# S5 state-space layer with GLU, sliding-window attention and squared-ReLU MLP

A Trainium2 kernel in Tile, and a series of changes to it. Each change is traced through the code, then its result is given.

The kernel runs an S5 state-space layer in two halves of 64 groups, then a gated projection, a squared-ReLU MLP, attention over 256 tokens and a second squared-ReLU MLP. SBUF is laid out by an `Arena` that hands out fixed word ranges inside slot tiles and refuses any range that is still in `live`; `Scope` and `Ring` rotate through such ranges. PSUM is one pool, `ps`, with 8 one-bank slots, and every `bank()` call competes for them. Generators interleave the stages so that TensorE, VectorE, ScalarE and GpSimd work at once, and in attention the tuples in `HS` give the tick of each stage for the two token tiles of a head group. Tile orders all reads and writes of the same bytes by data dependence, and `issue_after` adds edges where the order of issue matters.

## The inputs

The reference program's inputs, by name, type and shape:

~~~text
x: float32 [1, 256, 2048]
positions: int32 [1, 256]
s5_norm: float32 [1, 2048]
s5_a_re: float32 [1, 2, 128, 64]
s5_a_im: float32 [1, 2, 128, 64]
s5_log_step: float32 [1, 2, 128]
s5_b_re: float32 [1, 2, 128, 64, 16]
s5_b_im: float32 [1, 2, 128, 64, 16]
s5_c_re: float32 [1, 2, 128, 16, 64]
s5_c_im: float32 [1, 2, 128, 16, 64]
s5_d: float32 [1, 2048]
s5_w_glu_a: float32 [1, 2048, 2048]
s5_w_glu_b: float32 [1, 2048, 2048]
attn_norm: float32 [1, 2048]
attn_w_qkv: float32 [1, 2048, 2560]
attn_q_gain: float32 [1, 64]
attn_k_gain: float32 [1, 64]
attn_sink: float32 [1, 32]
attn_w_o: float32 [1, 2048, 2048]
mlp_norm: float32 [2, 2048]
mlp_w_up: float32 [2, 2048, 8192]
mlp_w_down: float32 [2, 8192, 2048]
~~~

## The kernel

This version passes the check below. Parts that the changes do not touch are left out, as marked.

~~~python
import math
from contextlib import ExitStack
import numpy as np
import concourse.bass as bass
import concourse.tile as tile
from concourse import mybir
from concourse.masks import make_identity
F32 = mybir.dt.float32
F32R = mybir.dt.float32r
I32 = mybir.dt.int32
AF = mybir.ActivationFunctionType
ALU = mybir.AluOpType
AX = mybir.AxisListType
P = 128
D = 2048
L = 256
FF = 8192
G = 128
T = 4
NC = L // T
KT = D // P
EPS = 1e-6
KQ = ((0, 1, 2, 3), (0, 1, 2, 3))
NEG = -1e30
HS = ((0, 5, 6, 7, 12, 13, 14, 15, 16), (1, 9, 10, 11, 19, 20, 21, 22, 23))
OT = 0.2
PF, EE, ER = 1, 6, 0.3
SB, SC = 0, 1
EK = {1: 7, 3: 6, 5: 5, 6: 4}
GM, GL, GA, GC = 1, 2, 3, 6
WP = range(9, 33)
QH = ("v", "vv", "vv", "v") + ("vv", "g") * 8
UH = ("vv", "vv", "gggg", "vv", "vv")
OH = ("v",) * 16
class Arena:
    def __init__(self, pool, bounds):
        self.pool, self.live = pool, {}
        self.slots = [[lo, hi, None, None] for lo, hi in zip(bounds, bounds[1:])]
    def get(self, name, shape, dtype=F32, top=False, at=None, lo=0):
        size = -(-int(np.prod(shape)) // 32) * 32
        kind = F32R if dtype == F32R else F32
        fits = []
        for s in self.slots:
            regs = sorted(r for r in self.live.values() if s[0] <= r[0] < s[1])
            if regs and s[2] != kind:
                continue
            end = max(s[0], lo)
            for a, b in regs + [(s[1], s[1])]:
                if at is not None:
                    if end <= at and at + size <= a:
                        fits.append((s, at))
                elif a - end >= size:
                    fits.append((s, a - size if top else end))
                end = max(end, b)
        assert fits and name not in self.live, (name, size, at, self.live)
        s, at = fits[-1 if top else 0]
        if s[2] != kind:
            tag = "slot%d" % s[0]
            s[2], s[3] = kind, self.pool.tile([P, s[1] - s[0]], kind, name=tag, tag=tag)
        self.live[name] = (at, at + size)
        at -= s[0]
        v = s[3][:, at:at + int(np.prod(shape))]
        if dtype != kind:
            v = v.bitcast(dtype)
        if len(shape) > 1:
            ax = "abcdef"[:len(shape)]
            v = v.rearrange("p (%s) -> p %s" % (" ".join(ax), " ".join(ax)), **dict(zip(ax, shape)))
        return v
    def free(self, *names):
        for n in names:
            for k in [k for k in self.live if k == n or k.startswith(n + "#")]:
                del self.live[k]
    def ring(self, name, n, shape, dtype=F32, at=None, lo=0):
        size = -(-int(np.prod(shape)) // 32) * 32
        return Ring([self.get("%s#%d" % (name, i), shape, dtype, at=None if at is None else at + i * size, lo=lo)
                     for i in range(n)])
class Ring:
    def __init__(self, tiles):
        self.tiles, self.i = tiles, -1
    def next(self):
        self.i = (self.i + 1) % len(self.tiles)
        return self.tiles[self.i]
class Scope:
    def __init__(self, ar, name, bufs, lo=0):
        self.ar, self.name, self.bufs, self.rings, self.lo = ar, name, bufs, {}, lo
    def reserve(self, name, n, dtype=F32, bufs=None):
        if name not in self.rings:
            self.rings[name] = self.ar.ring(self.name + "." + name, bufs or self.bufs, [n],
                                            F32R if dtype == F32R else F32, lo=self.lo)
    def tile(self, shape, dtype, name, bufs=None):
        n = int(np.prod(shape[1:]))
        self.reserve(name, n, dtype, bufs)
        t = self.rings[name].next()[:, :n]
        if dtype not in (F32, F32R):
            t = t.bitcast(dtype)
        if len(shape) > 2:
            ax = "abcdef"[:len(shape) - 1]
            t = t.rearrange("p (%s) -> p %s" % (" ".join(ax), " ".join(ax)), **dict(zip(ax, shape[1:])))
        return t
    def close(self):
        for n in self.rings:
            self.ar.free(self.name + "." + n)
def interleave(main, *others):
    others = [[g, r, 0.0] for g, r in others]
    for _ in main:
        for o in list(others):
            o[2] += o[1]
            while o[2] >= 1:
                o[2] -= 1
                if next(o[0], o) is o:
                    others.remove(o)
                    break
    for o in others:
        for _ in o[0]:
            pass
def later(g, n):
    for _ in range(n):
        yield
    yield from g
def steps(g, n):
    for _ in range(n):
        next(g, None)
def early(g, n):
    for _ in range(3 * n):
        yield next(g, None)
def drain(g):
    for _ in g:
        pass
class Kernel:
    def __init__(self, ctx, tc, d):
        self.ctx, self.tc, self.nc, self.d = ctx, tc, tc.nc, d
        nc = tc.nc
        self.const = ctx.enter_context(tc.tile_pool(name="const", bufs=1))
        self.ps = ctx.enter_context(tc.tile_pool(name="ps", bufs=8, space=bass.MemoryType.PSUM))
        self.small = ctx.enter_context(tc.tile_pool(name="small", bufs=2))
        self.ident = self.const.tile([P, P], F32, name="ident")
        make_identity(nc, self.ident)
        self.ones = self.const.tile([P, P], F32, name="ones")
        nc.vector.memset(self.ones, 1.0)
        self.ar = Arena(self.const, [0, 7168, 13312, 15360, 19456, 23552, 31744, 39936, 44032, 48128, 49664, 52224])
    def bank(self):
        return self.ps.tile([P, 512], F32, name="bank")
    def rsqrt_steps(self, y, v, n):
        e = self.nc.vector
        hv = self.small.tile([P, n], F32, name="rs_h")
        t = self.small.tile([P, n], F32, name="rs_t")
        e.tensor_scalar(y.bitcast(I32), v.bitcast(I32), -0.5, 1597463007.0, op0=ALU.mult, op1=ALU.add)
        e.tensor_scalar_mul(hv, v, -0.5)
        for _ in range(3):
            if n == 1:
                e.scalar_tensor_tensor(t, y, y[:, 0:1], hv, op0=ALU.mult, op1=ALU.mult)
            else:
                e.tensor_mul(t, y, y)
                e.tensor_mul(t, t, hv)
            yield
            self.rs = e.scalar_tensor_tensor(y, t, 1.5, y, op0=ALU.add, op1=ALU.mult)
            yield
    def rsqrt(self, y, v, n):
        drain(self.rsqrt_steps(y, v, n))
    def exp_steps(self, out, x, n, pool, r, res=None):
        v = self.nc.vector
        k = pool.tile([P, n], F32, name="ex_k")
        e = pool.tile([P, n], I32, name="ex_e")
        xc = pool.tile([P, n], F32, name="ex_x")
# ... lines 165 to 184 left out
    def sincos_steps(self, s, c, x, n, pool, k=None):
        nc, v = self.nc, self.nc.vector
        k = pool.tile([P, n], F32, name="sc_k") if k is None else k
        r = pool.tile([P, n], F32, name="sc_r")
        h = pool.tile([P, n], F32, name="sc_h")
# ... lines 190 to 204 left out
        yield
        nc.scalar.activation(h, r, AF.Sin, scale=0.5)
        yield
        v.scalar_tensor_tensor(h, h, -2.0, h, op0=ALU.mult, op1=ALU.mult)
        yield
        v.tensor_scalar_add(c, h, 1.0)
        yield
    def sincos(self, *a):
        drain(self.sincos_steps(*a))
    def cmul(self, e, o, a, b, t):
        e.tensor_mul(t[0], a[0], b[0])
        e.tensor_mul(t[1], a[1], b[1])
        e.tensor_sub(o[0], t[0], t[1])
        e.tensor_mul(t[0], a[0], b[1])
        e.tensor_mul(t[1], a[1], b[0])
        e.tensor_add(o[1], t[0], t[1])
    def s5_setup(self):
        nc, d, ar = self.nc, self.d, self.ar
        v, g, a, pe = nc.vector, nc.gpsimd, nc.scalar, nc.tensor
        prm = ar.get("prm", [3, G], at=45568)
        nc.sync.dma_start(prm, d["prm"])
        xc = ar.get("xc", [2, 32, T, 16], at=0)
        for h in range(2):
            nc.sync.dma_start(xc[:, h], d["xc"][:, h])
        gn = ar.get("gn", [2, 512], at=13312)
        dd = ar.get("dd", [P], at=4096)
        nc.scalar.dma_start(dd, d["dd"])
        nc.scalar.dma_start(gn, d["gn"])
        self.irep = ar.get("irep", [48], at=48128)
        nc.scalar.dma_start(self.irep, d["irep"])
        self.u = [ar.get("u%d" % h, [32, 2, NC], at=(39936, 19456)[h]) for h in range(2)]
        self.tab = ar.get("tab", [3, T, G], at=44032)
        self.ta = ar.get("ta", [2, 2 * T, G], at=49664)
        u2 = [ar.get("u2%d" % h, [32, 2, T * 16], at=(15360, 27648)[h]) for h in range(2)]
        sq = ar.get("sq", [64, 16], at=14336)
        tp = Scope(ar, "st", 1, 45952)
        tb = Scope(ar, "sb", 1, 23552)
        rstd = self.small.tile([P, T], F32, name="rstd")
        def norm():
            ss = tp.tile([P, 2, T], F32, name="ss")
            for h in range(2):
                for t in range(T):
                    a.activation(sq[:, :32], xc[:, h, :, t, :], AF.Square, accum_out=ss[:, h, t:t + 1])
                yield
            sps = self.bank()
            for h in range(2):
                pe.matmul(sps[:, :T], lhsT=dd, rhs=ss[:, h], start=(h == 0), stop=(h == 1))
            ms = tp.tile([P, T], F32, name="ms")
            v.tensor_scalar(ms, sps[:, :T], 1.0 / D, EPS, op0=ALU.mult, op1=ALU.add)
            for h in range(2):
                gb = gn[:, h].rearrange("p (g o c) -> p g o c", g=32, o=1).broadcast_to([P, 32, T, 16])
                g.tensor_mul(xc[:, h], xc[:, h], gb)
            self.ms = ms
        def scale(h):
            for t in range(T):
                xb = xc[:, h, :, t, :].rearrange("p g (o c) -> p g o c", o=1).broadcast_to([P, 32, 2, 16])
                o = u2[h].rearrange("p g x (t c) -> p g x t c", t=T)[:, :, :, T - 1 - t, :]
                a.mul(o, xb, rstd[:, t:t + 1])
                yield
        def utrans(h):
            for i in range(0, 32, 4):
                yield
                b = self.bank()
                for j in range(4):
                    pe.transpose(b[:, j * P:(j + 1) * P], u2[h][:, i + j].rearrange("p x c -> p (x c)"), self.ident)
                a.copy(self.u[h][:, i:i + 4].rearrange("p g r c -> p (g r c)"), b)
        def u_scale():
            with self.tc.issue_after(self.evac.ins):
                drain(scale(1))
            ar.free("xc")
        def u_trans(h):
            drain(utrans(h))
            ar.free("u2%d" % h)
        def tables():
            are, aim, lst = prm[:, 0], prm[:, 1], prm[:, 2]
            tb4 = self.bank().rearrange("p (k g) -> p k g", k=4)
            mag, xr, xi, sn, cs = (tp.tile([P, G], F32, name=n) for n in ("mag", "xr", "xi", "sn", "cs"))
            step = tb4[:, 0]
            lam = self.lam = tb.tile([P, 2, 5, G], F32, name="lam")
            t2 = self.t2 = tb.tile([P, 2, 5, G], F32, name="t2")
            yield from self.exp_steps(xr, lst, G, tp, tb4[:, 1], step)
            v.tensor_mul(xi, aim, step)
            v.tensor_mul(xr, are, step)
            yield
            yield from self.sincos_steps(sn, cs, xi, G, tp, tb4[:, 2])
            yield from self.exp_steps(mag, xr, G, tp, tb4[:, 3])
            v.memset(lam[:, 0, 0], 1.0)
            v.memset(lam[:, 1, 0], 0.0)
            v.tensor_mul(lam[:, 0, 1], mag, cs)
            v.tensor_mul(lam[:, 1, 1], mag, sn)
        def powers():
            lam, t2 = self.lam, self.t2
            for o, x, n in ((2, 1, 1), (3, 1, 2)):
                ov, av = lam[:, :, o:o + n], lam[:, :, x:x + n]
                br, bi = (lam[:, i:i + 1, x + n - 1:x + n].broadcast_to([P, 2, n, G]) for i in range(2))
                tv = t2[:, :, 0:n]
                v.tensor_mul(ov, av, br)
                v.tensor_mul(tv, av, bi)
                v.tensor_sub(ov[:, 0], ov[:, 0], tv[:, 1])
                v.tensor_add(ov[:, 1], ov[:, 1], tv[:, 0])
            H = P // 2
            tab = self.tab
            for lo in (0, H):
                s = slice(lo, lo + H)
                lr = lam[s, 0, 1:T + 1][:, ::-1] if lo else lam[s, 0, 1:T + 1]
                li = lam[s, 1, 1:T + 1][:, ::-1] if lo else lam[s, 1, 1:T + 1]
                a.copy(tab[s, 1], lr)
                v.scalar_tensor_tensor(tab[s, 0], lr, -1.0, li, op0=ALU.mult, op1=ALU.subtract)
                v.tensor_sub(tab[s, 2], li, lr)
            tabp = [self.bank()[:, :n * T * H].rearrange("p (k t g) -> p k t g", k=n, t=T) for n in (2, 1)]
            a.copy(tabp[0], tab[:, :2, :, :H])
            a.copy(tabp[1], tab[:, 2:, :, :H])
            self.tabp = [tabp[0][:, 0], tabp[0][:, 1], tabp[1][:, 0]]
            lb = self.lb = self.bank().rearrange("p (r q g) -> p r q g", r=2, q=2)
            for r, q, i, sg in ((0, 0, 0, 1.0), (0, 1, 1, 1.0), (1, 0, 1, -1.0), (1, 1, 0, 1.0)):
                a.mul(lb[:, r, q], lam[:, i, 4], sg)
        interleave(tables(), (later(norm(), 12), 0.5))
        drain(self.rsqrt_steps(rstd, self.ms, T))
        drain(scale(0))
        with self.tc.issue_after(self.rs.ins):
            powers()
        ar.free("sq", "gn", "dd")
        def out_tables():
            H = P // 2
            are, aim = prm[:, 0], prm[:, 1]
            lam, t2 = self.lam, self.t2
            t0, t1 = t2[:, 0, 0], t2[:, 1, 0]
            den, nr = (tp.tile([P, G], F32, name=n) for n in ("step", "mag"))
            f = tb.tile([P, 2, G], F32, name="f")
            g.tensor_mul(t0, are, are)
            g.tensor_mul(t1, aim, aim)
            g.tensor_add(den, t0, t1)
            v.reciprocal(den, den)
            g.tensor_scalar_add(nr, lam[:, 0, 1], -1.0)
            ni = lam[:, 1, 1]
            g.tensor_mul(t0, nr, are)
            g.tensor_mul(t1, ni, aim)
            g.tensor_add(t0, t0, t1)
            g.tensor_mul(f[:, 0], t0, den)
            g.tensor_mul(t0, ni, are)
            g.tensor_mul(t1, nr, aim)
            g.tensor_sub(t0, t0, t1)
            g.tensor_mul(f[:, 1], t0, den)
            yield
            fl = tb.tile([P, 2, T, G], F32, name="fl")
            fb = [f[:, i:i + 1].broadcast_to([P, T, G]) for i in range(2)]
            self.cmul(g, (fl[:, 0], fl[:, 1]), (lam[:, 0, :T], lam[:, 1, :T]), fb, (t2[:, 0, :T], t2[:, 1, :T]))
            yield
            ta = self.ta
            for dr in range(2):
                s = slice(dr * H, (dr + 1) * H)
                fr, fi = (fl[s, i] if dr == 0 else fl[s, i, ::-1] for i in range(2))
                for k, x, src, sg in ((0, 0, fr, 1.0), (0, 1, fi, -1.0), (1, 0, fi, -1.0), (1, 1, fr, -1.0)):
                    a.mul(ta[x * H:(x + 1) * H, k, dr * T:(dr + 1) * T], src, sg)
                    yield
        self.u_trans = u_trans
        return out_tables, u_scale, (tp, tb)
    def s5_a(self, h):
        nc, d = self.nc, self.d
        v, g, a, pe = nc.vector, nc.gpsimd, nc.scalar, nc.tensor
        H = P // 2
        e = v if h == 0 else g
        u, tab = self.u[h], self.tab
        def statein(b, pin):
            for i in range(0, 8, 4):
                bk = self.bank()
                for j in range(4):
                    gl = b * 8 + i + j
                    for ri in range(2):
                        for dr in range(2):
                            uu = u[:, gl // 2, gl % 2, :] if dr == 0 else u[:, gl // 2, gl % 2, ::-1]
                            c = (4 * ri + j) * NC
                            pe.matmul(bk[dr * H:(dr + 1) * H, c:c + NC],
                                      lhsT=pin[i // 4][:, j, ri, dr * H:(dr + 1) * H], rhs=uu, start=True, stop=True)
                o = self.states(h, b)[:, :, :, i:i + 4]
                bv = bk.rearrange("p (r g k) -> p k r g", r=2, g=4)
                if h == 0 and i:
                    v.tensor_copy(o, bv)
                else:
                    self.evac = a.copy(o, bv)
        prev = None
        for b in range(8):
            g0 = h * 64 + b * 8
            bc = self.r_bca.next()
            nc.sync.dma_start(bc, d["bca"][h * 8 + b])
            bs = self.r_bs.next()
            g.tensor_add(bs, bc[:, 0], bc[:, 1])
            q = self.r_q.next()
            for k, src in ((0, bc[:, 1]), (1, bs), (2, bc[:, 0])):
                tb = self.tabp[k][:, :, g0:g0 + 8] if h == 0 else tab[:, k, :, g0:g0 + 8]
                tb = tb.rearrange("p t (g o) -> p g t o", o=1).broadcast_to([P, 8, T, 16])
                sb = src.rearrange("p g (o c) -> p g o c", o=1).broadcast_to([P, 8, T, 16])
                e.tensor_mul(q[:, :, k], tb, sb)
                yield
            pin = [self.r_pin.next(), None]
            for i in range(0, 8, 2):
                if i == 4:
                    if prev is not None:
                        if b == 1:
                            self.u_trans(h)
                            self.st.append(self.ar.get("st%d" % h, [NC, 2, 64], at=(31744, 23552)[h]))
                        statein(*prev)
                        yield
                    pin[1] = self.r_pin.next()
                bk = self.bank()
                for j in range(2):
                    qf = q[:, i + j].rearrange("p k t c -> p (k t c)")
                    for ri in range(2):
                        pe.transpose(bk[:, (2 * j + ri) * P:(2 * j + ri + 1) * P], qf[:, ri * H:ri * H + P], self.ident)
                po = pin[i // 4][:, i % 4:i % 4 + 2].rearrange("p g r c -> p (g r c)")
                if h == 0 and i % 4:
                    v.tensor_copy(po, bk)
                else:
                    self.evac = a.copy(po, bk)
                yield
            prev = (b, pin)
        statein(*prev)
        yield
    def states(self, h, b):
        return self.st[h][:, :, :, b * 8:(b + 1) * 8]
    def s5_scan(self, h):
        v = self.nc.vector
        n, st, t = 64, self.st[h], self.sct
        lb = self.lb[:, :, :, h * n:(h + 1) * n]
        xy = self.bank()[:, :4 * n].rearrange("p (r q g) -> p r q g", r=2, q=2)
        for k in range(1, NC):
            yield v.tensor_mul(xy, lb, st[:, k - 1].rearrange("p r (o g) -> p r o g", o=1).broadcast_to([P, 2, 2, n]))
            yield v.tensor_add(t, xy[:, 0], st[:, k])
            yield v.tensor_add(st[:, k], xy[:, 1], t)
    def s5_expand_steps(self, e, h, b, at):
        nc, d = self.nc, self.d
        g0 = h * 64 + b * 8
        bc = self.r_bc.next()
        nc.sync.dma_start(bc, d["cp"][h * 8 + b])
        E = self.ex[h, b] = self.ar.get("E%d%d" % (h, b), [8, 2 * T, 16], at=at)
        w = self.wt
        for dr in range(2):
            o = E[:, :, T * dr:T * dr + T, :]
            yield
            for k, dst in ((0, o), (1, w)):
                tb = self.ta[:, k, dr * T:dr * T + T, g0:g0 + 8].rearrange("p s (g o) -> p g s o", o=1).broadcast_to([P, 8, T, 16])
                cb = bc[:, k, :, dr, :].rearrange("p g (o c) -> p g o c", o=1).broadcast_to([P, 8, T, 16])
                e.tensor_mul(dst, tb, cb)
            e.tensor_add(o, o, w)
    def s5_expand(self, *a):
        drain(self.s5_expand_steps(*a))
    def s5_kern(self, h, b, at=None):
        nc = self.nc
# ... lines 453 to 455 left out
        E = self.ex[h, b]
        if (h, m) not in self.tp:
            self.tp[h, m] = self.ar.get("tp%d%d" % (h, m), [16, 64], at=at)
        bk = self.bank()
        o = bk.rearrange("p (g t c) -> p g t c", g=8, t=T)
        w = bz[:, :544]
        sk = bz[:, 544:672].rearrange("p (g c) -> p g c", g=8)
        def mm(q, g, t, lhsT, rhs, start=False, stop=False):
            self.km = nc.tensor.matmul(o[q * 32:(q + 1) * 32, g, t], lhsT=lhsT, rhs=rhs, start=start, stop=stop, skip_group_check=True)
        al = slice(0, 8)
        for q, t in ((0, slice(0, 2)), (3, slice(2, T))):
            mm(q, al, t, w[:, 512:544], E[:, :, 0:2], start=True)
        for g in range(8):
            for k in range(2):
                for q in range(4):
                    dr, jj = q // 2, q % 2 * 2 + (k if q % 2 == 0 else 1 - k)
                    tk = T - 1 - jj
                    t, lag = (slice(tk, T), slice(0, T - tk)) if dr == 0 else (slice(0, tk + 1), slice(2 * T - 1 - tk, 2 * T))
                    c = (g * 2 + dr) * 32 + (0 if jj % 2 else 16)
                    mm(q, g, t, w[:, c:c + 32], E[:, g, lag], start=(g == 0 and k == 0 and q in (1, 2)), stop=(g == 7 and k == 1 and dr == 1))
        for k in range(2):
            for q in range(2):
# ... lines 478 to 480 left out
        x = b % 2 * 8
        self.kev = nc.scalar.copy(self.tp[h, m][:, x:x + 8].rearrange("p g c -> p (g c)"), bk)
    def s5_shift(self, h, b, eng):
        a = self.nc.scalar
        H = P // 2
        so = self.so[h, b] = self.r_so.next()
        sv = self.states(h, b)
        for ri, cp in ((0, a.copy), (1, eng)):
            s = slice(ri * H, (ri + 1) * H)
            cp(so[s, 0, 1:NC], sv[0:H, 0:NC - 1, ri])
            cp(so[s, 1, 0:NC - 1], sv[H:P, 0:NC - 1, ri][:, ::-1])
    def s5_inner(self, h, m):
        H = P // 2
        y = self.ybk[h, m] = self.bank()
        u, tp = self.u[h], self.tp[h, m]
        for x in range(2):
            for j in range(8):
                c = (x * 4 + j // 2) * 64
                self.nc.tensor.matmul(y[j % 2 * H:(j % 2 + 1) * H, c:c + 64], lhsT=u[:, m * 8 + x * 4 + j // 2, j % 2, :], rhs=tp[:, x * 8 + j],
                                      start=(x == 0 and j < 2), stop=False, skip_group_check=True)
        self.ar.free("tp%d%d" % (h, m))
    def s5_out(self, h, b):
        pe = self.nc.tensor
        H = P // 2
        E, so, y = self.ex[h, b], self.so[h, b], self.ybk[h, b // 2]
        for j in range(0, 8, 2):
            c = ((b % 2) * 4 + j // 2) * 64
            for n in range(2):
                for r in range(2):
                    self.om = pe.matmul(y[r * H:(r + 1) * H, c:c + 64], lhsT=so[:, n, :, j + r], rhs=E[:, j + r, n * T:(n + 1) * T, :], start=False,
                              stop=(n == 1), skip_group_check=True)
        self.ar.free("E%d%d" % (h, b))
        if b % 2 == 1:
            z = self.zt[h, b // 2] = self.r_z.next()
            self.nc.scalar.activation(z.rearrange("p t (g c) -> p g t c", g=8),
                                      self.ybk.pop((h, b // 2)).rearrange("p (g t c) -> p g t c", g=8, t=T), AF.Gelu_apprx_tanh)
    def s5_ztrans(self, h, kq):
        z = self.zt[h, kq]
        bk = self.bank()
        for t in range(T):
            self.nc.tensor.transpose(bk[:, t * P:(t + 1) * P], z[:, t], self.ident)
        bv = bk.rearrange("p (t r c) -> p r t c", t=T, r=2)
        o = [self.z[h][:, kq, :, i].rearrange("p r (t c) -> p r t c", t=T) for i in range(2)]
        self.nc.scalar.copy(o[0], bv)
        self.nc.vector.tensor_sub(o[1], bv, o[0].bitcast(F32))
    def wload(self):
        if self.wsrc:
            src = self.wsrc.pop(0)
            if src is None:
                self.wring(D)
                src = self.wsrc.pop(0)
            raw, hi, lo = (r.next() for r in self.wr)
            (self.nc.scalar if raw.shape[1] < D else self.nc.sync).dma_start(raw, src)
            how = self.whow.get(len(self.wsrc), "v")
            m = raw.shape[1] // len(how)
            for i, e in enumerate(how):
                c = slice(i * m, (i + 1) * m)
                self.nc.scalar.copy(hi[:, c], raw[:, c])
                (self.nc.gpsimd if e == "g" else self.nc.vector).tensor_sub(lo[:, c], raw[:, c], hi[:, c].bitcast(F32))
            self.wq.append((hi, lo))
    def wring(self, n):
        ar = self.ar
        ar.free("wraw", "whi", "wlo")
        at = ((9216, 10240), (13312, 14336, 15360), (16384, 17408, 18432)) if n < D else \
            ((19456, 21504), (7168, 9216, 11264), (13312, 15360, 17408))
        self.wr = [Ring([ar.get("%s#%d" % (m, o), [n], dt, at=o) for o in a])
                   for m, dt, a in zip(("wraw", "whi", "wlo"), (F32, F32R, F32R), at)]
    def wnext(self, ahead=1):
        while len(self.wq) < 1 + ahead and self.wsrc and not (self.wq and self.wsrc[0] is None):
            self.wload()
        return self.wq.pop(0)
    def mm3(self, out, xh, xl, wh, wl, first, last):
        pe = self.nc.tensor
        pe.matmul(out, lhsT=xh, rhs=wh, start=first, stop=False)
        pe.matmul(out, lhsT=xl, rhs=wh, start=False, stop=False)
        pe.matmul(out, lhsT=xh, rhs=wl, start=False, stop=last)
    def norm_begin(self, n):
        self.gain_src = self.d["gains"][n]
        self.act = self.ar.get("act", [KT, 2, L], F32R, at=23552)
        self.ss = self.small.tile([P, 2, 4], F32, name="ss")
    def norm_gain(self, cb):
        gain = self.tmp.tile([P, 512], F32, name="gain")
        self.nc.sync.dma_start(gain, self.gain_src[:, cb * 512:(cb + 1) * 512])
        return gain
    def norm_pre(self, cb, tt, gain, hg):
        nc = self.nc
        r = self.resid[:, tt, cb * 512:(cb + 1) * 512]
        nc.gpsimd.tensor_mul(hg, r, gain)
        sq = self.tmp.tile([P, 512], F32, name="sq")
        nc.scalar.activation(sq, r, AF.Square, accum_out=self.ss[:, tt, cb:cb + 1])
# ... lines 571 to 578 left out
    def norm_end(self, tt):
        nc = self.nc
        if tt == 0:
            self.rstd = self.small.tile([P, 2], F32, name="rstd")
        ms = self.small.tile([P, 1], F32, name="ms")
# ... lines 584 to 586 left out
    def rstd_row(self, rb):
        nc = self.nc
        bk = self.bank()
        for tt in range(2):
            dg = self.small.tile([P, P], F32, name="dg")
# ... lines 592 to 594 left out
    def zk(self, kt):
        return self.z[kt // 8][:, KQ[kt // 8][(kt % 8) // 2], kt % 2]
# ... lines 597 to 608 left out
    def glu_banks(self):
        return [[self.bank() for _ in range(2)] for _ in range(2)]
# ... lines 611 to 627 left out
    def glu_post(self, cb, bk):
# ... lines 629 to 632 left out
        for tt in range(2):
# ... lines 634 to 639 left out
            sg = self.tmp.tile([P, 512], F32, name="sq")
            nc.scalar.activation(sg, yb, AF.Sigmoid)
            y = self.tmp.tile([P, 512], F32, name="hg")
# ... lines 643 to 662 left out
    def mlp(self, nxt, fin):
# ... lines 664 to 667 left out
        rb = pool.tile([P, L], F32, name="rb", bufs=1)
        hTs = [ar.get("hT#%d" % i, [n, L], at=o) for i, (n, o) in enumerate(((32, 31744), (16, 39936), (16, 44032)))]
        def hT(kt):
            return hTs[0][:, kt] if kt < 32 else hTs[kt // 16 - 1][:, kt % 16]
        act = self.act
        def up_mm(bk, wh, wl, kts):
            for kt in kts:
                pe.matmul(bk, lhsT=wh[:, kt], rhs=act[:, kt].rearrange("p x c -> p (x c)"), start=(kt == 0), stop=False)
                pe.matmul(bk[:, :L], lhsT=wl[:, kt], rhs=act[:, kt, 0], start=False, stop=(kt == KT - 1))
        def up_post(fb, bk):
            t = pool.tile([P, L], F32, name="up_t")
            nc.scalar.copy(t, bk[:, L:])
            s = pool.tile([P, L], F32, name="up_s")
            nc.vector.tensor_add(s, bk[:, :L], t)
            nc.vector.scalar_tensor_tensor(s, s, 0.0, rb, op0=ALU.max, op1=ALU.mult)
            nc.scalar.activation(hT(fb), s, AF.Square)
        def wup():
            return (w.rearrange("p (k c) -> p k c", k=KT) for w in self.wnext())
# ... lines 686 to 710 left out
        NK = FF // P
        def split(kt):
            hh = pool.tile([P, L], F32R, name="hh", bufs=3)
            hl = pool.tile([P, L], F32R, name="hl", bufs=3)
            nc.scalar.copy(hh, hT(kt))
            nc.vector.tensor_sub(hl, hT(kt), hh.bitcast(F32))
            return hh, hl
        def down(kt, tt, hh, hl, wh, wl, cbs=range(4)):
            ts = slice(tt * P, (tt + 1) * P)
            for x, w in ((hh, wh), (hl, wh), (hh, wl)):
                for cb in cbs:
                    pe.matmul(bks[tt][cb], lhsT=x[:, ts], rhs=w[:, cb * 512:(cb + 1) * 512],
                              start=(kt == 0 and w is wh and x is hh), stop=(kt == NK - 1 and w is wl))
# ... lines 724 to 757 left out
        def post(tt):
            for cb in range(4):
                self.norm_post(cb, tt, hx[:, tt, cb])
                yield
# ... lines 762 to 773 left out
    def attn(self, fin):
        pool = Scope(self.ar, "at", 2, 39936)
        fin = self.attn_(pool, fin)
        pool.close()
        self.ar.free("aT")
        return fin
    def attn_setup(self, pool):
        nc, d, v = self.nc, self.d, self.nc.vector
        pos = pool.tile([P, 2], I32, name="pos", bufs=1)
        fr = pool.tile([P, 32], F32, name="fr", bufs=1)
        gq = pool.tile([P, 2, 64], F32, name="gq", bufs=1)
        self.bias = pool.tile([P, 2, L], F32, name="bias", bufs=1)
        self.sink = pool.tile([P, 32], F32, name="sink", bufs=1)
        for t, n in ((pos, "pos"), (fr, "freq"), (gq, "qkg"), (self.bias, "band"), (self.sink, "sink")):
            nc.gpsimd.dma_start(t, d[n])
        pf = pool.tile([P, 2], F32, name="pf", bufs=1)
        v.tensor_copy(pf, pos)
        self.ropeA = pool.tile([P, 2, 2, 64], F32, name="ropeA", bufs=1)
        self.ropeB = pool.tile([P, 2, 2, 64], F32, name="ropeB", bufs=1)
        ang = pool.tile([P, 2, 32], F32, name="ang", bufs=1)
        sn = pool.tile([P, 64], F32, name="sn", bufs=1)
        cs = pool.tile([P, 64], F32, name="cs", bufs=1)
# ... lines 796 to 805 left out
    def rope(self, pool, src, n, x, tt):
        v = self.nc.vector
        t1 = pool.tile([P, n, 2, 32], F32, name="rp_a") if n == 8 else self.tmp.tile([P, n, 2, 32], F32, name="gain")
        t2 = pool.tile([P, n, 2, 32], F32, name="rp_b", bufs=1) if n == 8 else self.tmp.tile([P, n, 2, 32], F32, name="sq")
        sv = src.rearrange("p (n s c) -> p n s c", n=n, s=2)
        A = self.ropeA[:, x, tt].rearrange("p (o s c) -> p o s c", o=1, s=2).broadcast_to([P, n, 2, 32])
        B = self.ropeB[:, x, tt].rearrange("p (o s c) -> p o s c", o=1, s=2).broadcast_to([P, n, 2, 32])
# ... lines 813 to 816 left out
    def head_r(self, pool, src, n, tt, scale, name):
        nc, v = self.nc, self.nc.vector
        sq = self.tmp.tile([P, 512], F32, name="sq")
        nc.scalar.activation(sq[:, :n * 64], src, AF.Square, scale=self.rstd[:, tt:tt + 1])
        ms = self.small.tile([P, n], F32, name="hms")
        v.reduce_sum(ms, sq[:, :n * 64].rearrange("p (n c) -> p n c", n=n), axis=AX.X)
        v.tensor_scalar(ms, ms, 1.0 / 64, EPS, op0=ALU.mult, op1=ALU.add)
        r = pool.tile([P, n], F32, name=name)
# ... lines 825 to 827 left out
    def attn_head(self, pool, g, banks):
        nc, v, a, pe = self.nc, self.nc.vector, self.nc.scalar, self.nc.tensor
        kT, vt = self.kT, self.vt
        def stages(tt):
            s = {}
            def rot():
                s["r"] = self.head_r(pool, banks[tt], 8, tt, 0.125, "r8")
                s["q"] = self.rope(pool, banks[tt], 8, 0, tt)
            def turn():
# ... lines 837 to 839 left out
                s["qT"] = pool.tile([P, 4, P], F32, name="qT")
                a.copy(s["qT"].rearrange("p h c -> p (h c)"), bk)
                s["sm"] = pool.tile([P, 8, L], F32, name="sm")
                s["mx"] = self.small.tile([P, 8], F32, name="mx")
            def scores(hq):
                bks = [self.bank() for _ in range(2)]
                for i in range(2):
                    for j in range(2):
                        c = slice(j * 64, (j + 1) * 64)
                        pe.matmul(bks[j][:, i * L:(i + 1) * L], lhsT=s["qT"][c, 2 * hq + i], rhs=kT[c, g], start=True, stop=True)
                for i in range(2):
                    for j in range(2):
                        h = 2 * (2 * hq + i) + j
                        v.tensor_tensor_reduce(out=s["sm"][:, h], in0=bks[j][:, i * L:(i + 1) * L], in1=self.bias[:, tt],
                                               scale=1.0, scalar=-3.0e38, op0=ALU.add, op1=ALU.max, accum_out=s["mx"][:, h:h + 1])
            def soft():
                mx, sm = s["mx"], s["sm"]
                snk = self.sink[:, g * 8:(g + 1) * 8]
                nm = self.small.tile([P, 8], F32, name="nm")
                es = self.small.tile([P, 8], F32, name="es")
                den = self.small.tile([P, 8], F32, name="den")
                v.tensor_mul(mx, mx, s["r"])
                v.tensor_max(mx, mx, snk)
                v.tensor_scalar_mul(nm, mx, -1.0)
                v.tensor_add(es, snk, nm)
                a.activation(es, es, AF.Exp)
                for h in range(8):
                    a.activation(sm[:, h], sm[:, h], AF.Exp, scale=s["r"][:, h:h + 1], bias=nm[:, h:h + 1], accum_out=den[:, h:h + 1])
                v.tensor_add(den, den, es)
                v.reciprocal(den, den)
                for h in range(8):
                    v.tensor_scalar_mul(sm[:, h], sm[:, h], den[:, h:h + 1])
            def flip(hp):
                bk = self.bank()
                for j in range(2):
                    for kt in range(2):
                        pe.transpose(bk[:, (2 * j + kt) * P:(2 * j + kt + 1) * P], s["sm"][:, 2 * hp + j, kt * P:(kt + 1) * P], self.ident)
                pT = s["pT", hp] = pool.tile([P, 2, 2, P], F32, name="pT")
                a.copy(pT.rearrange("p a b c -> p (a b c)"), bk)
            def mix(hp):
                if hp == 0:
                    s["ob"] = self.bank()
                for j in range(2):
                    for kt in range(2):
                        pe.matmul(s["ob"][j * 64:(j + 1) * 64, hp * P:(hp + 1) * P], lhsT=vt[:, kt, g * 64:(g + 1) * 64],
                                  rhs=s["pT", hp][:, j, kt], start=(kt == 0), stop=(kt == 1))
                if hp == 3:
                    o = self.aT[:, g * 4:(g + 1) * 4, :, tt * P:(tt + 1) * P]
                    ov = s["ob"].rearrange("p (h c) -> p h c", h=4)
                    a.copy(o[:, :, 0], ov)
                    v.tensor_sub(o[:, :, 1], ov, o[:, :, 0].bitcast(F32))
            return [rot, turn, lambda: scores(0), lambda: (scores(1), soft()),
                    lambda: (flip(0), flip(1)), lambda: (mix(0), flip(2)), lambda: (mix(1), flip(3)), lambda: mix(2), lambda: mix(3)]
        return stages(0), stages(1)
    def proj(self, x, bk, kts, k0, kn):
        for kg in kts:
            wh, wl = (w.rearrange("p (k c) -> p k c", k=4) for w in self.wnext())
            for k in range(4):
                self.proj_tile(x, bk, kg, wh, wl, (0, 1), k0, kn, (k,))
                yield
    def proj_tile(self, x, bk, kg, wh, wl, tts, k0, kn, ks=range(4)):
        for k in ks:
            kt = kg * 4 + k
            for tt in tts:
                xh, xl = (x[:, kt, i, tt * P:(tt + 1) * P] for i in range(2))
                self.mm3(bk[tt], xh, xl, wh[:, k], wl[:, k], kt == k0, kt == kn)
    def attn_(self, pool, fin):
        nc, v, a, pe = self.nc, self.nc.vector, self.nc.scalar, self.nc.tensor
        pool.reserve("sm", 8 * L)
        self.attn_setup(pool)
        self.kT = pool.tile([P, 4, L], F32, name="kT", bufs=1)
        self.vt = pool.tile([P, 2, L], F32, name="vt", bufs=1)
        bk = [self.bank() for _ in range(2)]
        kw = []
        posted = self.posted
        for kg in range(3):
            with self.tc.issue_after(posted[0].ins), self.tc.issue_after(posted[1].ins):
                wh, wl = (w.rearrange("p (k c) -> p k c", k=4) for w in self.wnext(1 if kg < 2 else 0))
            kw.append((wh, wl))
# ... lines 919 to 931 left out
        for tt in range(2):
            kb = bk[tt][:, :L]
            r = self.head_r(pool, kb, 4, tt, 1.0, "rk")
            kn = self.tmp.tile([P, 4, 64], F32, name="hg")
# ... lines 936 to 938 left out
            kd = pool.tile([P, 4, 2, 64], F32, name="pT")
# ... lines 940 to 942 left out
        def keys(tt):
            b = self.bank()
            for j in range(4):
                pe.transpose(b[:, j * P:(j + 1) * P], kr[tt][:, j].rearrange("p a c -> p (a c)"), self.ident)
            a.copy(self.kT[:, :, tt * P:(tt + 1) * P], b.rearrange("p (g c) -> p g c", g=4))
# ... lines 948 to 968 left out
        def fin(cb):
            gain = self.norm_gain(cb)
            hg = []
            for tt in range(2):
                cs = slice(cb * 512, (cb + 1) * 512)
                v.tensor_add(self.resid[:, tt, cs], self.resid[:, tt, cs], ob[cb][tt])
                hg.append(self.tmp.tile([P, 512], F32, name="hg"))
# ... lines 976 to 980 left out
        def fins(*cbs):
            for cb in cbs:
                yield from fin(cb)
# ... lines 984 to 989 left out
    def run(self):
# ... lines 991 to 1012 left out
        for t in tmps:
            t.close()
        ar.free("prm")
        self.r_bz = Ring([ar.get("bz#%d" % at, [672], at=at) for at in (12544, 48832, 45568, 46240, 46912)])
        order = range(8)
# ... lines 1018 to 1020 left out
        def expand(h, *bs):
            for b in bs:
                yield from self.s5_expand_steps(g, h, b, (at1 if h else at0)[b])
# ... lines 1024 to 1032 left out
        steps(ek, 3 * PF)
        drain(q[0])
        q.append(self.s5_scan(1))
        interleave(self.s5_a(1), (early(ek, EE - PF), ER))
        ar.free("bca", "bs", "q", "pin", "tab")
        drain(ek)
        ar.free("bc#12032")
        self.r_bc.tiles[1] = ar.get("bc#6656", [2, 8, 2, 16], at=6656)
        self.r_bc.i = 1
        def sc(n):
            steps(q[1], 3 * n)
        sc(SB)
        self.r_so = ar.ring("so", 2, [2, NC, 8], at=4096)
        self.r_z = ar.ring("zt", 1, [T, P], at=6144)
        for so in self.r_so.tiles:
            g.memset(so[:, 0, 0:1], 0.0)
            g.memset(so[:, 1, NC - 1:NC], 0.0)
        for m in range(2, 4):
            self.s5_inner(0, m)
        ar.free("bz#45568", "bz#46240", "bz#46912")
        del self.r_bz.tiles[2:]
        self.r_bz.i = 0
        prev = None
        for i, b in enumerate(order):
# ... lines 1057 to 1061 left out
            if i in EK:
                drain(expand(1, EK[i]))
                with self.tc.issue_after(self.om.ins):
                    self.s5_kern(1, EK[i], att[1][EK[i] // 2])
            if i == 7:
                drain(expand(1, 3))
            if i % 2:
                prev = b // 2
            elif prev is not None:
                self.s5_ztrans(0, prev)
        self.s5_ztrans(0, prev)
        ar.free("st0", "u0")
        drain(expand(1, 0, 1, 2))
        ar.free("ta")
        self.wring(D // 2)
        raw = self.wr[0].tiles
        raw += [ar.get("wx#%d" % at, [D // 2], at=at) for at in (40960, 41984)]
        ge = self.glu_early()
        def glu(n, m=GM):
            for _ in range(n):
                next(ge, None)
                sc(m)
# ... lines 1084 to 1116 left out
DD = np.ascontiguousarray(np.tile(np.eye(H2, dtype=np.float32), (2, 2)))
IREP = np.concatenate([np.zeros((P, 16), np.float32), np.tile(np.eye(16, dtype=np.float32), (8, 1)), np.zeros((P, 16), np.float32)], axis=1)
GPERM = (np.arange(2)[:, None, None] * 64 + np.arange(2)[None, None, :] * 32 + np.arange(32)[None, :, None]).reshape(-1)
def lay_s5(x, s5_norm, s5_a_re, s5_a_im, s5_log_step, s5_b_re, s5_b_im, s5_c_re, s5_c_im, s5_d, **_):
    c = np.ascontiguousarray
    def gp(t):
        return t[:, GPERM].transpose(0, 2, 1).reshape(P, G)
    lst = np.broadcast_to(s5_log_step[0][:, :, None], (2, G, H2))
    prm = np.stack([gp(s5_a_re[0]), gp(s5_a_im[0]), gp(lst)], axis=1)
    B = [t[0][:, GPERM] for t in (s5_b_re, s5_b_im)]
    C = [t[0][:, GPERM] for t in (s5_c_re, s5_c_im)]
# ... lines 1128 to 1153 left out
    def blocks(w, k):
        w = w.reshape(KT // k, k, P, -1, 512).transpose(3, 0, 2, 1, 4)
        return w
# ... lines 1157 to 1167 left out
TOK = 4 * (np.arange(L) % NC) + np.arange(L) // NC
FREQ = (np.float32(10000.0) ** (-np.arange(32, dtype=np.float32) * np.float32(2.0) / np.float32(64))).astype(np.float32)
BAND = np.ascontiguousarray(
    np.where(np.abs(TOK[:, None] - TOK[None, :]) <= 128, 0.0, NEG).astype(np.float32).reshape(2, P, L).transpose(1, 0, 2))
def kernel(**inputs):
# ... lines 1173 to 1177 left out
    d = {k: nc.dram_tensor("in_" + k, t.shape, mybir.dt.from_np(t.dtype), kind="ExternalInput").ap()
         for k, t in arrays.items()}
    d["out"] = nc.dram_tensor("out", (P, 2, D), F32, kind="ExternalOutput").ap()
# ... lines 1181 to 1188 left out
~~~

## The check

Each version is built for the chip and then run in the instruction-level simulator with its race detector on. The run must end, and the outputs must be finite and agree with the reference within bounds. A version can fail by a data race (a PSUM bank conflict among them), a semaphore race, a deadlock, NaN or inf, wrong values, a read of memory that it has not written, or a refusal by the build. The simulator fills memory that was never written with NaN and refuses most reads of bytes that still belong to an earlier tile. Tile gives a tile its slot at its first write; tiles of one tag take their slots in the order in which the code first writes them, while other ready work may be reordered; a deadlock over slots is found when the kernel is built.

## Change 1, to the kernel above

~~~diff
--- before.py
+++ after.py
@@ -234,7 +234,7 @@
         nc.scalar.dma_start(self.irep, d["irep"])
         self.u = [ar.get("u%d" % h, [32, 2, NC], at=(39936, 19456)[h]) for h in range(2)]
         self.tab = ar.get("tab", [3, T, G], at=44032)
-        self.ta = ar.get("ta", [2, 2 * T, G], at=49664)
+        self.ta = ar.get("ta", [2, G, 2 * T], at=49664)
         u2 = [ar.get("u2%d" % h, [32, 2, T * 16], at=(15360, 27648)[h]) for h in range(2)]
         sq = ar.get("sq", [64, 16], at=14336)
         tp = Scope(ar, "st", 1, 45952)
@@ -355,7 +355,8 @@
                 s = slice(dr * H, (dr + 1) * H)
                 fr, fi = (fl[s, i] if dr == 0 else fl[s, i, ::-1] for i in range(2))
                 for k, x, src, sg in ((0, 0, fr, 1.0), (0, 1, fi, -1.0), (1, 0, fi, -1.0), (1, 1, fr, -1.0)):
-                    a.mul(ta[x * H:(x + 1) * H, k, dr * T:(dr + 1) * T], src, sg)
+                    o = ta[x * H:(x + 1) * H, k, :, dr * T:(dr + 1) * T].rearrange("p g s -> p s g")
+                    a.mul(o, src, sg)
                     yield
         self.u_trans = u_trans
         return out_tables, u_scale, (tp, tb)
@@ -442,7 +443,7 @@
             o = E[:, :, T * dr:T * dr + T, :]
             yield
             for k, dst in ((0, o), (1, w)):
-                tb = self.ta[:, k, dr * T:dr * T + T, g0:g0 + 8].rearrange("p s (g o) -> p g s o", o=1).broadcast_to([P, 8, T, 16])
+                tb = self.ta[:, k, g0:g0 + 8, dr * T:dr * T + T].rearrange("p g (s o) -> p g s o", o=1).broadcast_to([P, 8, T, 16])
                 cb = bc[:, k, :, dr, :].rearrange("p g (o c) -> p g o c", o=1).broadcast_to([P, 8, T, 16])
                 e.tensor_mul(dst, tb, cb)
             e.tensor_add(o, o, w)
@@ -484,11 +485,11 @@
         a = self.nc.scalar
         H = P // 2
         so = self.so[h, b] = self.r_so.next()
-        sv = self.states(h, b)
+        sv = self.states(h, b).rearrange("p k r g -> p g r k")
         for ri, cp in ((0, a.copy), (1, eng)):
             s = slice(ri * H, (ri + 1) * H)
-            cp(so[s, 0, 1:NC], sv[0:H, 0:NC - 1, ri])
-            cp(so[s, 1, 0:NC - 1], sv[H:P, 0:NC - 1, ri][:, ::-1])
+            cp(so[s, :, 0, 1:NC], sv[0:H, :, ri, 0:NC - 1])
+            cp(so[s, :, 1, 0:NC - 1], sv[H:P, :, ri, 0:NC - 1][:, :, ::-1])
     def s5_inner(self, h, m):
         H = P // 2
         y = self.ybk[h, m] = self.bank()
@@ -507,7 +508,7 @@
             c = ((b % 2) * 4 + j // 2) * 64
             for n in range(2):
                 for r in range(2):
-                    self.om = pe.matmul(y[r * H:(r + 1) * H, c:c + 64], lhsT=so[:, n, :, j + r], rhs=E[:, j + r, n * T:(n + 1) * T, :], start=False,
+                    self.om = pe.matmul(y[r * H:(r + 1) * H, c:c + 64], lhsT=so[:, j + r, n, :], rhs=E[:, j + r, n * T:(n + 1) * T, :], start=False,
                               stop=(n == 1), skip_group_check=True)
         self.ar.free("E%d%d" % (h, b))
         if b % 2 == 1:
@@ -1042,11 +1043,11 @@
         def sc(n):
             steps(q[1], 3 * n)
         sc(SB)
-        self.r_so = ar.ring("so", 2, [2, NC, 8], at=4096)
+        self.r_so = ar.ring("so", 2, [8, 2, NC], at=4096)
         self.r_z = ar.ring("zt", 1, [T, P], at=6144)
         for so in self.r_so.tiles:
-            g.memset(so[:, 0, 0:1], 0.0)
-            g.memset(so[:, 1, NC - 1:NC], 0.0)
+            g.memset(so[:, :, 0, 0:1], 0.0)
+            g.memset(so[:, :, 1, NC - 1:NC], 0.0)
         for m in range(2, 4):
             self.s5_inner(0, m)
         ar.free("bz#45568", "bz#46240", "bz#46912")
~~~

The change reorders `ta` to put groups before lags and `so` to put groups before direction and time, and rewrites their writers and readers to match. Two things are to be checked: whether every access of `so` in `s5_shift`, the memsets and `s5_out` names the same group, direction and time under the new order, and whether the writes of `ta` in `out_tables` match its reads in `s5_expand_steps`.

`so` now has free dimensions `[8, 2, NC]`, that is group, direction, time, and a ring tile is still 1024 words. `s5_shift` permutes the states from `p k r g` to `p g r k`. `so[s, :, 0, 1:NC]` and `sv[0:H, :, ri, 0:NC - 1]` are then both 64 partitions by 8 groups by 63 times, and `[:, :, ::-1]` reverses axis 2, which is time. The memsets fill time 0 of direction 0 and time 63 of direction 1 for all 8 groups, so each direction has all 64 times written on both partition halves. `s5_out` takes `so[:, j + r, n, :]`: group `j + r`, direction `n` and 64 times, which match the 64 rows of `y[r * H:(r + 1) * H, c:c + 64]`.

`ta` is `[2, G, 2 * T]`, 2048 words as with `[2, 2 * T, G]`. The write selects `k`, all 128 groups and lags `dr * T:(dr + 1) * T`, then permutes to `p s g`; `src` comes from `fl`, lag before group. The read selects the same `k` and lags for groups `g0:g0 + 8` and appends the broadcast axis of 16. Writer and reader agree index by index.

Verdict: it passes the check.

Result: the version passed the check.

## Change 2, on top of change 1

~~~diff
--- before.py
+++ after.py
@@ -22,7 +22,7 @@
 EPS = 1e-6
 KQ = ((0, 1, 2, 3), (0, 1, 2, 3))
 NEG = -1e30
-HS = ((0, 5, 6, 7, 12, 13, 14, 15, 16), (1, 9, 10, 11, 19, 20, 21, 22, 23))
+HS = ((0, 5, 6, 7, 11, 12, 13, 14, 15, 17), (1, 9, 10, 11, 18, 19, 20, 21, 22, 23))
 OT = 0.2
 PF, EE, ER = 1, 6, 0.3
 SB, SC = 0, 1
@@ -868,8 +868,7 @@
                     a.activation(sm[:, h], sm[:, h], AF.Exp, scale=s["r"][:, h:h + 1], bias=nm[:, h:h + 1], accum_out=den[:, h:h + 1])
                 v.tensor_add(den, den, es)
                 v.reciprocal(den, den)
-                for h in range(8):
-                    v.tensor_scalar_mul(sm[:, h], sm[:, h], den[:, h:h + 1])
+                s["den"] = den
             def flip(hp):
                 bk = self.bank()
                 for j in range(2):
@@ -881,16 +880,24 @@
                 if hp == 0:
                     s["ob"] = self.bank()
                 for j in range(2):
+                    h = 2 * hp + j
                     for kt in range(2):
-                        pe.matmul(s["ob"][j * 64:(j + 1) * 64, hp * P:(hp + 1) * P], lhsT=vt[:, kt, g * 64:(g + 1) * 64],
-                                  rhs=s["pT", hp][:, j, kt], start=(kt == 0), stop=(kt == 1))
+                        pe.matmul(s["ob"][:, h * 64:(h + 1) * 64], lhsT=s["pT", hp][:, j, kt], rhs=vt[:, kt, g * 64:(g + 1) * 64],
+                                  start=(kt == 0), stop=(kt == 1))
                 if hp == 3:
-                    o = self.aT[:, g * 4:(g + 1) * 4, :, tt * P:(tt + 1) * P]
-                    ov = s["ob"].rearrange("p (h c) -> p h c", h=4)
-                    a.copy(o[:, :, 0], ov)
-                    v.tensor_sub(o[:, :, 1], ov, o[:, :, 0].bitcast(F32))
+                    s["o"] = pool.tile([P, 8, 64], F32, name="o")
+                    v.tensor_mul(s["o"], s["ob"].rearrange("p (h c) -> p h c", h=8),
+                                 s["den"].rearrange("p (h o) -> p h o", o=1).broadcast_to([P, 8, 64]))
+            def back():
+                bk = self.bank()
+                for j in range(4):
+                    pe.transpose(bk[:, j * P:(j + 1) * P], s["o"][:, 2 * j:2 * j + 2].rearrange("p h c -> p (h c)"), self.ident)
+                o = self.aT[:, g * 4:(g + 1) * 4, :, tt * P:(tt + 1) * P]
+                ov = bk.rearrange("p (h c) -> p h c", h=4)
+                a.copy(o[:, :, 0], ov)
+                v.tensor_sub(o[:, :, 1], ov, o[:, :, 0].bitcast(F32))
             return [rot, turn, lambda: scores(0), lambda: (scores(1), soft()),
-                    lambda: (flip(0), flip(1)), lambda: (mix(0), flip(2)), lambda: (mix(1), flip(3)), lambda: mix(2), lambda: mix(3)]
+                    lambda: (flip(0), flip(1)), lambda: (mix(0), flip(2)), lambda: (mix(1), flip(3)), lambda: mix(2), lambda: mix(3), back]
         return stages(0), stages(1)
     def proj(self, x, bk, kts, k0, kn):
         for kg in kts:
~~~

The change moves the softmax division from `sm` to the output of `mix`, which now puts tokens on partitions, and adds a transposing stage `back` with new `HS` ticks. Two things are to be checked: whether each `den` can keep its slot in `small` from `soft` to `mix(3)` under the order `HS` gives, and whether `back` writes `aT` in the head and token layout its readers expect.

`small` has 2 slots per tag. `HS` puts `soft` at ticks 7 and 11 and `mix(3)` at 15 and 22, so one group holds two `den` tiles. A third `den` waits for the `tensor_mul` in the oldest tile's `mix(3)`. That `tensor_mul` needs its own `den` and `s["ob"]`, made from `vt` and `pT`; none of these reads a later `den`, so the slot comes back. Both rows of `HS` have ten entries for ten stages, and the last tick, 23, was already the last tick of the version it starts from.

`mix` now writes tokens on partitions and head `h` in columns `h * 64`. The Trainium skill's page "PSUM — Partial Sum Buffer" says a starting matmul clears written bits, not data, so earlier heads' finished sums survive. `den` is per token, and its broadcast matches. `back` transposes heads `2 * j` and `2 * j + 1` together: channel `c` of the pair's second head lands on partition 64 + `c`, pair `j` in columns `j * P`. The removed matmuls put it at those rows and columns, so `aT` keeps tile `g * 4 + j` and token columns `tt * P`.

Verdict: it passes the check.

Result: the version passed the check.

## Change 3, on top of change 2

~~~diff
--- before.py
+++ after.py
@@ -889,7 +889,7 @@
                     v.tensor_mul(s["o"], s["ob"].rearrange("p (h c) -> p h c", h=8),
                                  s["den"].rearrange("p (h o) -> p h o", o=1).broadcast_to([P, 8, 64]))
             def back():
-                bk = self.bank()
+                bk = s["ob"]
                 for j in range(4):
                     pe.transpose(bk[:, j * P:(j + 1) * P], s["o"][:, 2 * j:2 * j + 2].rearrange("p h c -> p (h c)"), self.ident)
                 o = self.aT[:, g * 4:(g + 1) * 4, :, tt * P:(tt + 1) * P]
~~~

The change makes `back` transpose into the bank `s["ob"]` that `mix` filled, instead of taking a new one from `bank()`. Two things are to be checked: whether `ps` with its 8 slots can serve every bank first written while `s["ob"]` is held until `back`, and whether the transposes overwrite `s["ob"]` only after the `tensor_mul` into `s["o"]` has read it.

A slot of `ps` returns after the last access to its bank. The last access to `s["ob"]` moves from the `tensor_mul` in `mix(3)`, ticks 15 and 22, to the `a.copy` and `v.tensor_sub` in `back`, ticks 17 and 23. `back` itself now takes no slot: its transposes need `s["o"]`, `self.ident` and the bank already held, and the evacuation writes `self.aT` in SBUF. The banks for `flip(2)` and `flip(3)` are taken before `mix(3)`, while `s["ob"]` had to be held in any case. A bank first written during the added ticks may wait for this slot, but the instructions that release it wait for no bank, so no circle forms among the 8 slots.

The `tensor_mul` is one instruction: it reads all 512 columns of `s["ob"]` and writes all 8 by 64 elements of `s["o"]`. Each transpose reads `s["o"][:, 2 * j:2 * j + 2]`, so it depends on that instruction's output and cannot overwrite `s["ob"]` before the read is done. The four transposes cover columns 0 to 511, and `ov` reads exactly these.

Verdict: it passes the check.

Result: the version passed the check.

## Change 4, to the kernel above

This one passes the check and is taken as given; later changes start from it.

~~~diff
--- before.py
+++ after.py
@@ -251,16 +251,22 @@
                 pe.matmul(sps[:, :T], lhsT=dd, rhs=ss[:, h], start=(h == 0), stop=(h == 1))
             ms = tp.tile([P, T], F32, name="ms")
             v.tensor_scalar(ms, sps[:, :T], 1.0 / D, EPS, op0=ALU.mult, op1=ALU.add)
-            for h in range(2):
-                gb = gn[:, h].rearrange("p (g o c) -> p g o c", g=32, o=1).broadcast_to([P, 32, T, 16])
-                g.tensor_mul(xc[:, h], xc[:, h], gb)
             self.ms = ms
-        def scale(h):
+        def gain1():
+            gb = gn[:, 1].rearrange("p (g o c) -> p g o c", g=32, o=1).broadcast_to([P, 32, T, 16])
+            g.tensor_mul(xc[:, 1], xc[:, 1], gb)
+        def place(h, t):
+            return u2[h].rearrange("p g x (t c) -> p g x t c", t=T)[:, :, :, T - 1 - t, :]
+        def scale0():
+            gb = gn[:, 0].rearrange("p (g c) -> p g c", g=32)
             for t in range(T):
-                xb = xc[:, h, :, t, :].rearrange("p g (o c) -> p g o c", o=1).broadcast_to([P, 32, 2, 16])
-                o = u2[h].rearrange("p g x (t c) -> p g x t c", t=T)[:, :, :, T - 1 - t, :]
-                a.mul(o, xb, rstd[:, t:t + 1])
-                yield
+                o = place(0, t)
+                v.scalar_tensor_tensor(o[:, :, 0], xc[:, 0, :, t, :], rstd[:, t:t + 1], gb, op0=ALU.mult, op1=ALU.mult)
+                a.copy(o[:, :, 1], o[:, :, 0])
+        def scale1():
+            for t in range(T):
+                xb = xc[:, 1, :, t, :].rearrange("p g (o c) -> p g o c", o=1).broadcast_to([P, 32, 2, 16])
+                a.mul(place(1, t), xb, rstd[:, t:t + 1])
         def utrans(h):
             for i in range(0, 32, 4):
                 yield
@@ -270,8 +276,9 @@
                 a.copy(self.u[h][:, i:i + 4].rearrange("p g r c -> p (g r c)"), b)
         def u_scale():
             with self.tc.issue_after(self.evac.ins):
-                drain(scale(1))
-            ar.free("xc")
+                gain1()
+                scale1()
+            ar.free("xc", "gn")
         def u_trans(h):
             drain(utrans(h))
             ar.free("u2%d" % h)
@@ -320,10 +327,10 @@
                 a.mul(lb[:, r, q], lam[:, i, 4], sg)
         interleave(tables(), (later(norm(), 12), 0.5))
         drain(self.rsqrt_steps(rstd, self.ms, T))
-        drain(scale(0))
-        with self.tc.issue_after(self.rs.ins):
-            powers()
-        ar.free("sq", "gn", "dd")
+        scale0()
+        powers()
+        u_trans(0)
+        ar.free("sq", "dd")
         def out_tables():
             H = P // 2
             are, aim = prm[:, 0], prm[:, 1]
@@ -401,7 +408,8 @@
                 if i == 4:
                     if prev is not None:
                         if b == 1:
-                            self.u_trans(h)
+                            if h:
+                                self.u_trans(h)
                             self.st.append(self.ar.get("st%d" % h, [NC, 2, 64], at=(31744, 23552)[h]))
                         statein(*prev)
                         yield
~~~

## Change 5, on top of change 4

~~~diff
--- before.py
+++ after.py
@@ -272,7 +272,8 @@
                 yield
                 b = self.bank()
                 for j in range(4):
-                    pe.transpose(b[:, j * P:(j + 1) * P], u2[h][:, i + j].rearrange("p x c -> p (x c)"), self.ident)
+                    uu = u2[h][:, i + j].rearrange("p x c -> p (x c)") if h else u2[h][:, i + j].broadcast_to([P, 2, T * 16])
+                    pe.transpose(b[:, j * P:(j + 1) * P], uu, self.ident)
                 a.copy(self.u[h][:, i:i + 4].rearrange("p g r c -> p (g r c)"), b)
         def u_scale():
             with self.tc.issue_after(self.evac.ins):
@@ -328,7 +329,8 @@
         interleave(tables(), (later(norm(), 12), 0.5))
         drain(self.rsqrt_steps(rstd, self.ms, T))
         scale0()
-        powers()
+        with self.tc.issue_after(self.rs.ins):
+            powers()
         u_trans(0)
         ar.free("sq", "dd")
         def out_tables():
~~~

The change passes half 0's transposes a `broadcast_to` view of `u2[0]` instead of a flattened one, and puts `powers` back under `issue_after(self.rs.ins)`. Two things are to be checked: whether `pe.transpose` accepts the three-dimensional `uu` and delivers the same 128 rows as the flat view, and whether the edges from `self.rs` to the instructions of `powers` close no cycle with slots or data.

`u2[0]` is `[32, 2, T * 16]`, so `u2[h][:, i + j]` already has shape `[P, 2, 64]`, and `broadcast_to([P, 2, T * 16])` asks for that same shape. Nothing is repeated: the view steps 64 words over `x` and 1 word over `c`, which is the order of `"p x c -> p (x c)"`. The Trainium skill's page "SBUF — State Buffer" describes an engine operand as a start address with several step and count pairs; here the two pairs address the same 128 consecutive words as the flat view, so 2 by 64 is a legal input of 128 columns, and they become the same 128 output rows. `scale0` writes `x` = 0 on VectorE and `x` = 1 by `a.copy`, so every column holds data.

`self.rs` is the last `scalar_tensor_tensor` of `rsqrt_steps(rstd, self.ms, T)`. Its inputs are `y`, `t` and the constant 1.5; behind them stand `ms`, the `sps` bank, `ss` and `xc`. None is written in `powers`. `powers` first writes its three banks, two for `tabp` and one for `lb`, after `sps` in code order, so `sps` waits for no slot of theirs. Every added edge points from `self.rs` forward, and no path leads back.

Verdict: it passes the check.

Result: the version passed the check.

## Change 6, on top of change 4

~~~diff
--- before.py
+++ after.py
@@ -260,9 +260,7 @@
         def scale0():
             gb = gn[:, 0].rearrange("p (g c) -> p g c", g=32)
             for t in range(T):
-                o = place(0, t)
-                v.scalar_tensor_tensor(o[:, :, 0], xc[:, 0, :, t, :], rstd[:, t:t + 1], gb, op0=ALU.mult, op1=ALU.mult)
-                a.copy(o[:, :, 1], o[:, :, 0])
+                v.scalar_tensor_tensor(place(0, t)[:, :, 0], xc[:, 0, :, t, :], rstd[:, t:t + 1], gb, op0=ALU.mult, op1=ALU.mult)
         def scale1():
             for t in range(T):
                 xb = xc[:, 1, :, t, :].rearrange("p g (o c) -> p g o c", o=1).broadcast_to([P, 32, 2, 16])
@@ -272,7 +270,8 @@
                 yield
                 b = self.bank()
                 for j in range(4):
-                    pe.transpose(b[:, j * P:(j + 1) * P], u2[h][:, i + j].rearrange("p x c -> p (x c)"), self.ident)
+                    uu = u2[h][:, i + j].rearrange("p x c -> p (x c)") if h else u2[h][:, i + j].broadcast_to([P, 2, T * 16])
+                    pe.transpose(b[:, j * P:(j + 1) * P], uu, self.ident)
                 a.copy(self.u[h][:, i:i + 4].rearrange("p g r c -> p (g r c)"), b)
         def u_scale():
             with self.tc.issue_after(self.evac.ins):
~~~

The change drops the `a.copy` that filled the second copy in `u2[0]`, and gives half 0's transposes a `broadcast_to` view of `u2[h][:, i + j]`. Two things are to be checked: whether every element of `u2[0]` that `uu` addresses has been written by `scale0`, and whether `pe.transpose` accepts the three-dimensional `uu` as a 128-column input.

`u2[0]` has two copies per group, `[32, 2, T * 16]`, in words 15360 to 19455. `scale0` now writes only `place(0, t)[:, :, 0]`, so over the four values of `t` it fills copy 0, 64 columns of each group. No other printed instruction writes half 0's copy 1. `u2[h][:, i + j]` has shape `[P, 2, 64]`, and `broadcast_to([P, 2, T * 16])` requests exactly `[P, 2, 64]`. The copy axis already has extent 2, so its step stays 64 words and does not become 0. `uu` with `x` = 1 addresses copy 1, which was never written and which the simulator holds as NaN.

The second place holds: 2 by 64 is 128 columns, an input that `pe.transpose` can take, with output rows in the order `x`, `c`. Columns 64 to 127 of every input become rows 64 to 127 of the bank `b` in `utrans(0)`, so each such row is NaN across all four transposes. `a.copy` then reads these rows for `self.u[0]`. On a chip these rows would be leftover bytes, and `statein` contracts over all 128 partitions of `u`, so the states would be wrong there too.

Verdict: it produces NaN or inf.

Result: the version produced NaN or inf.

~~~text
NonfiniteError: bank_186 has 32768 nan elements, 50%
~~~
